# A change to a kernel

A Trainium2 kernel in Tile for eight cores. Each change is traced through the code before it is run; then its result is given, and at the end why.

## The inputs

From the reference program:

~~~python
D_MODEL = 2048
BATCH = 1
SEQ = 256
DEPTH = 1
MIX_WIDTH = D_MODEL
ATTN_WIDTH = MIX_WIDTH // 2
N_ATTN_HEADS = 8
HEAD_DIM = ATTN_WIDTH // N_ATTN_HEADS
ROT_DIM = HEAD_DIM // 4
ROPE_THETA = 500000.0
MOBA_BLOCK = 256
MOBA_TOPK = 3
Q_CHUNK = 32
REC_WIDTH = MIX_WIDTH - ATTN_WIDTH
N_REC_BLOCKS = 16
REC_BLOCK_DIM = REC_WIDTH // N_REC_BLOCKS
CONV_WIDTH = 4
RGLRU_C = 8.0
IN_COLS = 3 * ATTN_WIDTH + 2 * REC_WIDTH
D_FF = ((8 * D_MODEL // 3 + 127) // 128) * 128
FFN_HALF = 0.5
EPS = 1e-6
kernel_name = "macaron_moba_rglru_hybrid_layer"
_drawn_inputs = setup_float32
def setup_float32(seed: int = 0) -> dict:
    key = jax.random.key(0)
    ks = jax.random.split(key, 32)
    f32 = jnp.float32
    L = DEPTH
    def nrm(k, shape, scale):
        return jax.random.normal(k, shape, f32) * scale
    def gain(k, n):
        return 1.0 + 0.05 * jax.random.normal(k, (L, n), f32)
    a0 = jax.random.uniform(ks[13], (L, REC_WIDTH), f32, 0.9, 0.999)
    return {
        "x": nrm(ks[0], (BATCH, SEQ, D_MODEL), 1.0),
        "ffn1_pre_g": gain(ks[1], D_MODEL),
        "ffn1_w_gate_up": nrm(ks[2], (L, D_MODEL, 2 * D_FF), D_MODEL ** -0.5),
        "ffn1_w_down": nrm(ks[3], (L, D_FF, D_MODEL), D_FF ** -0.5),
        "ffn1_post_g": gain(ks[4], D_MODEL),
        "mix_pre_g": gain(ks[5], D_MODEL),
        "w_in": nrm(ks[6], (L, D_MODEL, IN_COLS), D_MODEL ** -0.5),
        "conv_w": nrm(ks[7], (L, CONV_WIDTH, REC_WIDTH), CONV_WIDTH ** -0.5),
        "conv_b": nrm(ks[8], (L, REC_WIDTH), 0.01),
        "rg_w_a": nrm(ks[9], (L, N_REC_BLOCKS, REC_BLOCK_DIM, REC_BLOCK_DIM), REC_BLOCK_DIM ** -0.5),
        "rg_b_a": nrm(ks[10], (L, REC_WIDTH), 0.01),
        "rg_w_x": nrm(ks[11], (L, N_REC_BLOCKS, REC_BLOCK_DIM, REC_BLOCK_DIM), REC_BLOCK_DIM ** -0.5),
        "rg_b_x": nrm(ks[12], (L, REC_WIDTH), 0.01),
        "rg_lambda": jnp.log(a0) - jnp.log1p(-a0),
        "attn_out_g": gain(ks[14], ATTN_WIDTH),
        "rec_out_g": gain(ks[15], REC_WIDTH),
        "w_out": nrm(ks[16], (L, MIX_WIDTH, D_MODEL), MIX_WIDTH ** -0.5),
        "mix_post_g": gain(ks[17], D_MODEL),
        "ffn2_pre_g": gain(ks[18], D_MODEL),
        "ffn2_w_gate_up": nrm(ks[19], (L, D_MODEL, 2 * D_FF), D_MODEL ** -0.5),
        "ffn2_w_down": nrm(ks[20], (L, D_FF, D_MODEL), D_FF ** -0.5),
        "ffn2_post_g": gain(ks[21], D_MODEL),
    }
def setup_float32(seed=0):
    import zlib
    import numpy as np
    out = dict(_drawn_inputs(seed))
    spreads = {}
    factors = {'conv_b': 3.109, 'rg_b_a': 42.243, 'rg_b_x': 26.089, 'ffn2_post_g': 3.493}
    for name, (base, spread) in spreads.items():
        noise = np.random.default_rng([zlib.crc32(name.encode()), seed]).standard_normal(out[name].shape)
        drawn = base * np.exp(spread * noise) if base else spread * noise
        out[name] = __import__('jax').numpy.asarray(drawn.astype(out[name].dtype))
    for name, factor in factors.items():
        out[name] = (out[name] * factor).astype(out[name].dtype)
    return out
def setup_inputs():
    return {k: jnp.asarray(v).astype(jnp.bfloat16) for k, v in setup_float32(0).items()}
~~~

## The kernel

This version passes the check below. Lines that stand in the diff are not repeated here, as marked.

~~~python
import numpy as np
import ml_dtypes
from contextlib import ExitStack
import concourse.bass as bass
from concourse import mybir
C8 = ("core_a", "core_b", "hbm")
BF = mybir.dt.bfloat16
F32 = mybir.dt.float32
I32 = mybir.dt.int32
# ... lines 10 to 15 stand in the diff
    return {
        "ffn1_w_down": (None, C8, None),
        "ffn2_w_down": (None, C8, None),
        "w_out": (None, None, C8),
        "conv_w": (None, None, C8),
        "conv_b": (None, C8),
        "rg_w_a": (None, C8, None, None),
        "rg_b_a": (None, C8),
        "rg_w_x": (None, C8, None, None),
        "rg_b_x": (None, C8),
        "rg_lambda": (None, C8),
        "attn_out_g": (None, C8),
# ... lines 28 to 34 stand in the diff
    for m in range(16):
# ... lines 36 to 63 stand in the diff
        sp = es.enter_context(tc.sbuf_pool(name="scr", bufs=2))
        pp = es.enter_context(tc.psum_pool(name="ps", bufs=1))
        ep = tc.alloc_tile_pool(name="early", bufs=1)
        def bank(dt=F32):
            return pp.tile([128, 512 if dt == F32 else 1024], dt, tag="b", bufs=6, name="bk")
# ... lines 69 to 85 stand in the diff
        warm = ep.tile([128, 512], BF, name="warm")
# ... lines 87 to 92 stand in the diff
        Y.dma_start(xt[0][:, 0:1024], x0[0:128, 0:1024])
        Y.dma_start(vg[:], vec("ffn1_pre_g"))
        Y.dma_start(xt[0][:, 1024:2048], x0[0:128, 1024:2048])
        GU = {1: [], 2: []}
        def load_gu(n, k):
            W = ins[f"ffn{n}_w_gate_up"][0].rearrange("(k p) (t c) -> p k t c", p=128, t=2)
# ... lines 99 to 161 stand in the diff
        hAB = [ap.tile([128, 8, 16, 16], BF, name=f"hAB{h}") for h in range(2)]
        mg = two([128, 8, 258], BF, "mg")
        yr = two([128, 256], BF, "yr")
        fin = [hAB[h][:].rearrange("p r k a -> p r (k a)") for h in range(2)]
        shared = [t[:] for hh in recv for t in hh]
        shared += [t[:] for l in (mg, yr, hAB) for t in l]
        cc = es.enter_context(tc.collective(replica_groups=GROUPS, shared_outs=shared, sems=20))
        nsem = [0]
        def xfer(out, in_, **kw):
            s = cc.sems[nsem[0]]
            nsem[0] += 1
            inc = cc.remote_dma_broadcast_einops(out, in_, remote_sem=s, **kw)
            cc.wait_inc(s, inc, acquire=[out])
        A2A = "R (S a) f -> S (R a) f"
        def newton(v, shape, pool, tag, iters=2):
            y = pool.tile(shape, F32, tag=tag + "y", name="rsy")
            t = pool.tile(shape, F32, tag=tag + "t", name="rst")
            V.tensor_scalar(y.bitcast(I32)[:], v.bitcast(I32)[:], -0.5, 1597463007.0, ALU.mult, ALU.add)
            for _ in range(iters):
                V.tensor_tensor(t[:], y[:], y[:], ALU.mult)
                V.scalar_tensor_tensor(t[:], t[:], -0.5, v[:], ALU.mult, ALU.mult)
                V.scalar_tensor_tensor(y[:], t[:], 1.5, y[:], ALU.add, ALU.mult)
# ... lines 184 to 190 stand in the diff
        wps = bank()
        for _ in range(7):
            T.matmul(wps[:], warm[:, 0:128], warm[:], start=True, stop=True)
        hT = [ep.tile([128, 16, 128], BF, name=f"hT1_{h}") for h in range(2)]
        g1 = cp.tile([128, 16], F32, name="g1")
        def x_in(h, q):
            tp = sbank(BF)
            for k in range(4):
                kk = 4 * q + k
                T.transpose(tp[:, 128 * k:128 * k + 128], xt[h][:, 128 * kk:128 * kk + 128], ident[:])
            V.tensor_tensor(
                hT[h][:, 4 * q:4 * q + 4, :], tp[:, 0:512].rearrange("p (k t) -> p k t", k=4),
                g1[:, 4 * q:4 * q + 4].unsqueeze(2).broadcast_to([128, 4, 128]), ALU.mult)
        vps = sbank(BF)
        T.transpose(vps[:, 0:16], vg[:], ident[0:16, 0:16])
        V.tensor_copy(g1[:], vps[:, 0:16])
        for q in range(4):
            x_in(0, q)
        def gu_mm(w, hsrc, k, banks):
            st, en = k == 0, k == 15
            b0, b1, b2 = banks
            plan = []
            for t in range(2):
# ... lines 214 to 234 stand in the diff
                    if cols == 256:
                        V.tensor_tensor(gs.rearrange("p (j t) -> p j t", j=2), g.rearrange("p (j t) -> p j t", j=2),
                                        rbc[0:parts].unsqueeze(1).broadcast_to([parts, 2, 128]), ALU.mult)
# ... lines 238 to 283 stand in the diff
            S.activation(sq2[:], xnew[:].rearrange("p k a -> p (k a)"), ACT.Square)
# ... lines 285 to 291 stand in the diff
            yield
        def ffn1_norm(h):
            ps = sbank()
            for k in range(16):
# ... lines 296 to 389 stand in the diff
        n1 = ffn1_norm(1)
        ep.release()
        mp = tc.alloc_tile_pool(name="mix", bufs=2, reuse_waits="tile")
        xrb = mp.tile([128, 260], BF, bufs=1, name="xrb")
        V.memset(xrb[:, 0:3], 0.0)
        hrec = mp.tile([128, 256], F32, bufs=1, name="hrec")
        qk, vt = [], []
        v3 = lambda o: o.rearrange("p (r a) -> p r a", r=8)
        def proj(h, s, out):
            for k in range(16):
                T.matmul(v3(out), win[s][:, k, :], hAB[h][:, :, k, :], start=k == 0, stop=k == 15)
        def mixer(h):
            t0 = 128 * h
            msg = ap.tile([128, 258], BF, name=f"msg{h}")
            bx = bank()
            proj(h, 3, bx[:, 0:128])
            S.copy(xrb[:, 3 + t0:3 + t0 + 128], bx[:, 0:128])
            yield
            bqk = bank()
            proj(h, 0, bqk[:, 0:128])
            bc = bank()
            for j in range(4):
                T.matmul(bc[:, 0:128], cdg[:, j, :], xrb[:, t0 + j:t0 + j + 128], start=j == 0, stop=j == 3)
            xcb = mp.tile([128, 128], BF, tag="xcb", name="xcb")
            S.activation(xcb[:], bc[:, 0:128], ACT.Identity, bias=cbias)
            xc = mp.tile([128, 128], F32, tag="xc", name="xc")
            V.tensor_scalar(xc[:], bc[:, 0:128], cbias, None, ALU.add)
            proj(h, 1, bqk[:, 128:256])
# ... lines 418 to 423 stand in the diff
            tr = mp.tile([128, 2, 128], F32, tag="tr", name="tr")
            for i in range(2):
                S.activation(tr[:, i, :], bgt[:, 128 * i:128 * i + 128], ACT.Tanh, scale=0.5, bias=bh[:, i:i + 1])
            tv = mp.tile([128, 128], F32, tag="tv", name="tv")
            av = mp.tile([128, 128], F32, tag="av", name="av")
# ... lines 429 to 454 stand in the diff
                T.matmul(bs[:, 0:128], qkb[:, 0, :], qk[0][:, 1, :], start=True, stop=True)
            T.matmul(bs[:, t0:t0 + 128], ident[:], mask, start=True, stop=False)
            T.matmul(bs[:, t0:t0 + 128], qkb[:, 0, :], qkb[:, 1, :], start=False, stop=True)
            sc = 128.0 ** -0.5
            mx = mp.tile([128, 4], F32, tag="mx", name="mx")
            V.tensor_reduce(mx[:, 0:1], bs[:, 0:nk], AX.X, ALU.max)
# ... lines 461 to 489 stand in the diff
            sqr = mp.tile([128, 128], BF, tag="sqr", name="sqr")
            S.activation(sqr[:], rc[:], ACT.Square)
            V.tensor_scalar(msg[:, 128:256], rc[:], grc, None, ALU.mult)
            bo = bank()
            for b in range(h + 1):
                T.matmul(bo[:, 0:128], vt[b][:], pT[:, 128 * b:128 * b + 128], start=b == 0, stop=b == h)
# ... lines 496 to 501 stand in the diff
            V.tensor_copy(msg[:, 256:258], st[:, 0:2])
            xfer(mg[h][:], msg[:], repeat="R p f -> S p R f")
            yield
        def out_proj(h):
            bo = bank()
            for i in range(2):
                for r in range(8):
                    T.matmul(bo[:, 256 * i:256 * i + 256], mg[h][:, r, 128 * i:128 * i + 128], wout[:, 8 * i + r, :],
# ... lines 510 to 517 stand in the diff
            V.scalar_tensor_tensor(yb[:], bo[:, 256:512], ry[:, 1:2], ya[:], ALU.mult, ALU.add)
# ... lines 519 to 535 stand in the diff
        next(n0)
        next(n0)
        next(n0)
        out_proj(1)
        n1 = mix_norm(1)
        hid2 = []
        for h in range(2):
            bks = [bank() for _ in range(3)]
            for k in range(16):
                for f in gu_mm(GU[2][k], hAB[h][:, :, k, :], k, bks):
# ... lines 546 to 601 stand in the diff
~~~

## The check

Each version is built for the chip and then run in the instruction-level simulator with its race detector on. The run must end, and the outputs must be finite and agree with the reference within bounds. A version can fail by a data race, a semaphore race, a deadlock, NaN or inf, wrong values, a read of memory that it has not written, or a refusal by the build. The simulator fills memory that was never written with NaN and refuses most reads of bytes that still belong to an earlier tile. Tile gives a tile its slot at its first write; tiles of one tag take their slots in the order in which the code first writes them, while other ready work may be reordered; a deadlock over slots is found when the kernel is built.

## Change 1, to the kernel above

~~~diff
--- before.py
+++ after.py
@@ -10,6 +10,7 @@
 ACT = mybir.ActivationFunctionType
 ALU = mybir.AluOpType
 AX = mybir.AxisListType
+ENG = mybir.EngineType
 EPS = 1e-6
 GROUPS = [list(range(8))]
 def input_shard_spec():
@@ -28,7 +29,7 @@
         "rec_out_g": (None, C8),
     }
 def _consts():
-    cb = np.zeros((128, 512), np.float32)
+    cb = np.zeros((128, 576), np.float32)
     cb[:, 0:128] = 1.0 / 2048
     q = np.arange(128)
     cb[:, 128:256] = np.where(q[None, :] > q[:, None], -1e30, 0.0)
@@ -36,28 +37,29 @@
         cb[m + 16, 256 + m] = -1.0
         cb[m, 256 + 16 + m] = 1.0
     for p in range(128):
-        cb[p, 288 + p % 16] = 0.5
-    cb[:, 336] = 1.0 / 1024
-    cf = np.zeros((128, 768), np.float32)
+        cb[p, 288 + p % 16] = 1.0
+        cb[p, 304 + 8 * (p % 16) + 7] = 1.0
+    for c in range(8):
+        cb[c, 440 + c:568:8] = 1.0
+    cb[:, 570] = 1.0 / 1024
+    cs = np.zeros((32, 512), np.float32)
     inv = 500000.0 ** (-np.arange(0, 32, 2, dtype=np.float32) / np.float32(32))
     ang = np.arange(256, dtype=np.float32)[None, :] * inv.astype(np.float32)[:, None]
-    cf[0:32, 0:256] = np.concatenate([np.cos(ang), np.cos(ang)], 0)
-    cf[0:32, 256:512] = np.concatenate([np.sin(ang), np.sin(ang)], 0)
-    t = np.arange(128) % 16
-    cf[:, 512:640] = (t[:, None] == t[None, :]) / 2048.0
-    cf[:, 640:768] = 1.0
-    cb[:, 304:320] = cb[:, 288:304]
-    cb[:, 288:304] = 0.0
-    return cb.astype(ml_dtypes.bfloat16), cf
+    cs[:, 0:256] = np.concatenate([np.cos(ang), np.cos(ang)], 0)
+    cs[:, 256:512] = np.concatenate([np.sin(ang), np.sin(ang)], 0)
+    t = np.arange(128) // 8
+    ct = ((t[:, None] == t[None, :]) / 2048.0).astype(np.float32)
+    return cb.astype(ml_dtypes.bfloat16), cs, ct
 def kernel(tc, ins, outs):
     nc = tc.nc
     V, S, T, G, Y = nc.vector, nc.scalar, nc.tensor, nc.gpsimd, nc.sync
     pid = nc.sync.partition_id()
-    cb_np, cf_np = _consts()
+    cb_np, cs_np, ct_np = _consts()
     cb_d = nc.inline_tensor(cb_np, name="cbf16")
-    cf_d = nc.inline_tensor(cf_np, name="cf32")
+    cs_d = nc.inline_tensor(cs_np, name="cossin")
+    ct_d = nc.inline_tensor(ct_np, name="ctok")
     with ExitStack() as es:
-        es.enter_context(tc.manual_schedule(engines={mybir.EngineType.PE}))
+        es.enter_context(tc.manual_schedule(engines={ENG.PE, ENG.Activation, ENG.DVE, ENG.Pool}))
         wp = es.enter_context(tc.sbuf_pool(name="wts", bufs=1))
         cp = es.enter_context(tc.sbuf_pool(name="cst", bufs=1))
         ap = es.enter_context(tc.sbuf_pool(name="act", bufs=1))
@@ -69,17 +71,20 @@
         def sbank(dt=F32):
             return pp.tile([128, 512 if dt == F32 else 1024], dt, tag="s", bufs=2, name="sbk")
         dmas = []
-        def wload(out, in_):
+        def wload(out, in_, depth=3):
             d = Y.dma_start(out, in_)
-            if len(dmas) >= 3:
+            if len(dmas) >= depth:
                 tc.add_manual_dep(
-                    d.ins, dmas[-3].ins.name,
+                    d.ins, dmas[-depth].ins.name,
                     mybir.DependencyInfo(mybir.DependencyClass.Sync, mybir.DependencyReason.DATA),
                     reason="few loads in flight",
                 )
             dmas.append(d)
             return d
+        def lnexp_tables():
+            S.add_instruction(mybir.InstLoadActFuncSet(name=nc.get_next_instruction_name(), ins=[], outs=[], act_func_set_id=6))
         vec = lambda n: ins[n].rearrange("o (k p) -> (o k) p", p=128)
+        lnexp_tables()
         ident = cp.tile([128, 128], BF, name="ident")
         G.memset(ident[:], 0.0)
         G.affine_select(ident[:], ident[:], pattern=[[-1, 128]], compare_op=ALU.not_equal, fill=1.0, base=0, channel_multiplier=1)
@@ -87,6 +92,11 @@
         V.memset(warm[:], 0.0)
         epst = cp.tile([128, 1], F32, name="epst")
         V.memset(epst[:], EPS)
+        dumt = cp.tile([128, 1], F32, name="dumt")
+        onef = cp.tile([128, 128], F32, name="onef")
+        V.memset(onef[:], 1.0)
+        def touch(f):
+            S.activation(dumt[:], epst[:], f)
         xt = [ep.tile([128, 2048], BF, tag="xt", bufs=2, name="xt") for h in range(2)]
         x0 = ins["x"][0]
         vg = cp.tile([16, 128], BF, name="vg1")
@@ -99,63 +109,59 @@
             w = wp.tile([128, 2, 688], BF, tag="wgu", bufs=16, name="wgu")
             wload(w[:], W[:, k, :, bass.ds(pid * 688, 688)])
             GU[n].append(w)
-        KW = [128, 128, 128, 128, 112, 128]
-        wd = [wp.tile([128, 6, 512], BF, name=f"wd{c}") for c in range(4)]
-        for c in range(4):
-            G.memset(wd[c][64:128, 5, :], 0.0)
+        wd = [wp.tile([128, 5, 512], BF, name=f"wd{c}") for c in range(4)]
+        wdt = wp.tile([48, 2048], BF, name="wdt")
         def load_d(n):
             W = ins[f"ffn{n}_w_down"][0]
+            wload(wdt[:], W[640:688, :])
             for c in range(4):
-                cs = slice(512 * c, 512 * c + 512)
-                wload(wd[c][:, 0:4, :], W[0:512, cs].rearrange("(j p) f -> p j f", p=128))
-                wload(wd[c][0:112, 4, :], W[512:624, cs])
-                wload(wd[c][0:64, 5, :], W[624:688, cs])
+                wload(wd[c][:], W[0:640, 512 * c:512 * c + 512].rearrange("(j p) f -> p j f", p=128))
         load_gu(1, 0)
         load_gu(1, 1)
         wload(xt[1][:], x0[128:256, :])
         for k in range(2, 16):
             load_gu(1, k)
         load_d(1)
-        xo = cp.tile([32, 2048], BF, name="xo")
-        for h in range(2):
-            wload(xo[16 * h:16 * h + 16, :], x0[bass.ds(pid * 16 + 128 * h, 16), :])
         win = [wp.tile([128, 16, 128], BF, name=f"win{s}") for s in range(5)]
         WI = ins["w_in"][0].rearrange("(k p) (s c) -> p k s c", p=128, s=5)
-        for s in (3, 0, 1, 4, 2):
+        xo = cp.tile([32, 2048], BF, name="xo")
+        for i, s in enumerate((3, 0, 1, 4, 2)):
             for b in range(2):
                 wload(win[s][:, 8 * b:8 * b + 8], WI[:, 8 * b:8 * b + 8, s, bass.ds(pid * 128, 128)])
+            if i == 0:
+                for h in range(2):
+                    wload(xo[16 * h:16 * h + 16, :], x0[bass.ds(pid * 16 + 128 * h, 16), :], 4)
         wout = wp.tile([128, 16, 256], BF, name="wout")
         WO = ins["w_out"][0].rearrange("(k p) c -> p k c", p=128)
         for b in range(4):
             wload(wout[:, 4 * b:4 * b + 4], WO[:, 4 * b:4 * b + 4])
-        cf = cp.tile([128, 768], F32, name="cf")
-        cb = cp.tile([128, 512], BF, name="cb")
+        cb = cp.tile([128, 576], BF, name="cb")
+        cs = cp.tile([32, 512], F32, name="cs")
+        ct = cp.tile([128, 128], F32, name="ct")
         par = cp.tile([128, 128], BF, name="par")
         G.memset(par[:], 0.0)
         wab = cp.tile([128, 2, 128], BF, name="wab")
         G.memset(wab[:], 0.0)
-        G.dma_start(cf[:], cf_d[:, :])
-        G.dma_start(cb[:], cb_d[:, :])
         for i, n in enumerate(["ffn1_post_g", "mix_pre_g", "mix_post_g", "ffn2_pre_g"]):
             G.dma_start(par[16 * i:16 * i + 16, :], vec(n))
         G.dma_start(par[80:84, :], ins["conv_w"][0])
         for i, n in enumerate(["conv_b", "rg_b_a", "rg_b_x", "rg_lambda", "attn_out_g", "rec_out_g"]):
             G.dma_start(par[84 + i:85 + i, :], ins[n][:, :])
+        G.dma_start(cb[:], cb_d[:, :])
         for i, n in enumerate(["rg_w_a", "rg_w_x"]):
             for b in range(2):
                 G.dma_start(wab[64 * b:64 * b + 64, i, 64 * b:64 * b + 64], ins[n][0, b])
-        gfin = cp.tile([128, 256], BF, name="gfin")
-        for c in range(8):
-            G.dma_start(gfin[16 * c:16 * c + 16, :],
-                        ins["ffn2_post_g"][:, 256 * c:256 * c + 256].broadcast_to([16, 256]))
+        G.dma_start(cs[:], cs_d[:, :])
+        G.dma_start(ct[:], ct_d[:, :])
+        gf8 = cp.tile([8, 256], BF, name="gf8")
+        G.dma_start(gf8[:], ins["ffn2_post_g"].rearrange("o (c f) -> (o c) f", c=8))
         ones = cb[:, 0:128]
         mask = cb[:, 128:256]
         rotm = cb[0:32, 256:288]
-        sel = cb[:, 304:320]
-        selL = cb[:, 304:336]
-        selR = cb[:, 288:320]
-        onec = cb[:, 336:337]
-        onef = cf[:, 640:768]
+        sel = cb[:, 288:304]
+        spread = lambda c: cb[:, 311 - c:439 - c]
+        rep8 = cb[0:8, 440:568]
+        onec = cb[:, 570:571]
         def two(shape, dt, name):
             return [ap.tile(shape, dt, name=f"{name}{h}") for h in range(2)]
         recv = [[ap.tile([128, 1024], BF, name=f"rv{h}{c}") for c in range(2)] for h in range(2)]
@@ -184,7 +190,6 @@
             return y
         def act_rsqrt(src, shape, tag, scale=1.0):
             l = sp.tile(shape, F32, tag=tag, name="lnt")
-            S.add_instruction(mybir.InstLoadActFuncSet(name=nc.get_next_instruction_name(), ins=[], outs=[], act_func_set_id=6))
             S.activation(l[:], src, ACT.Ln, scale=scale, bias=epst[:])
             S.activation(l[:], l[:], ACT.Exp, scale=-0.5)
             return l
@@ -214,21 +219,18 @@
                 for j in range(4):
                     o = 256 * t + 128 * (j % 2)
                     plan.append(((b0, b1)[j // 2][:, o:o + 128], w[:, t, 128 * j:128 * j + 128], t == 0 and j % 2 == 0))
-            plan.append((b2[0:112, 0:128], w[:, 0, 512:624], True))
-            plan.append((b2[0:112, 128:256], w[:, 1, 512:624], False))
+            plan.append((b2[:, 0:128], w[:, 0, 512:640], True))
+            plan.append((b2[:, 128:256], w[:, 1, 512:640], False))
             return [(lambda o=o, lw=lw, f=f: T.matmul(o, lw, hsrc, start=st and f, stop=en, skip_group_check=True))
                     for o, lw, f in plan]
         def gu_tail(ws, hsrc, bk):
-            return [(lambda k=k, t=t: T.matmul(bk[64 * t:64 * t + 64, 256:384], ws[k][:, t, 624:688], hsrc(k), start=False,
+            return [(lambda k=k, t=t: T.matmul(bk[64 * t:64 * t + 48, 256:384], ws[k][:, t, 640:688], hsrc(k), start=False,
                                                stop=k == 15, skip_group_check=True, tile_position=(0, 64 * t)))
                     for k in range(16) for t in range(2)]
-        def ffn_evict(n, h, banks, rbc):
+        def ffn_evict(h, banks, rbc):
             b0, b1, b2 = banks
             hid = ap.tile([128, 6, 128], BF, tag=f"hid{h}", name="hid")
-            V.memset(hid[64:128, 5, :], 0.0)
             def glu(g, u, out, parts, cols, mid=None):
-                th = sp.tile([128, 256], F32, tag="th", bufs=3, name="th")
-                th = th[0:parts, 0:cols]
                 if rbc is not None:
                     gs = sp.tile([128, 256], F32, tag="gs", bufs=3, name="gs")
                     gs = gs[0:parts, 0:cols]
@@ -238,46 +240,61 @@
                     else:
                         V.tensor_tensor(gs, g, rbc[0:parts], ALU.mult)
                     g = gs
-                S.activation(th, g, ACT.Tanh, scale=0.5)
-                m = th if mid is None else mid
-                V.scalar_tensor_tensor(m, th, 1.0, g, ALU.add, ALU.mult)
-                V.tensor_tensor(out, m, u, ALU.mult)
-            for bi, bk in ((0, b0), (1, b1)):
-                glu(bk[:, 0:256], bk[:, 256:512], hid[:, 2 * bi:2 * bi + 2, :].rearrange("p j t -> p (j t)"), 128, 256)
-            glu(b2[0:112, 0:128], b2[0:112, 128:256], hid[0:112, 4, :], 112, 128)
+                if mid is None:
+                    th = sp.tile([128, 256], F32, tag="th", bufs=3, name="th")
+                    mid = th[0:parts, 0:cols]
+                S.activation(mid, g, ACT.Silu)
+                yield
+                V.tensor_tensor(out, mid, u, ALU.mult)
+                yield
             th2 = sp.tile([128, 128], F32, tag="th2", bufs=1, name="th2")
-            glu(b2[0:64, 256:384], b2[64:128, 256:384], hid[0:64, 5, :], 64, 128, th2[64:128, :])
+            gl = [glu(bk[:, 0:256], bk[:, 256:512], hid[:, 2 * bi:2 * bi + 2, :].rearrange("p j t -> p (j t)"), 128, 256)
+                  for bi, bk in ((0, b0), (1, b1))]
+            gl.append(glu(b2[:, 0:128], b2[:, 128:256], hid[:, 4, :], 128, 128))
+            gl.append(glu(b2[0:48, 256:384], b2[64:112, 256:384], hid[0:48, 5, :], 48, 128, th2[64:112, :]))
+            next(gl[0])
+            for i in range(4):
+                if i < 3:
+                    next(gl[i + 1])
+                next(gl[i])
             return hid
         parts = {}
-        def down(n, h, hid, c, scale, insert=None):
+        def down(h, hid, c, scale, insert=None, act=True):
             if c % 2 == 0:
                 parts[h] = sp.tile([128, 1024], BF, tag="part", bufs=3, name="part")
             bk = bank()
             for j in range(6):
-                kw = KW[j]
-                T.matmul(bk[:], hid[0:kw, j, :], wd[c][0:kw, j, :], start=j == 0, stop=j == 5)
+                if j < 5:
+                    T.matmul(bk[:], hid[:, j, :], wd[c][:, j, :], start=j == 0, stop=False)
+                else:
+                    T.matmul(bk[:], hid[0:48, 5, :], wdt[:, 512 * c:512 * c + 512], start=False, stop=True)
                 if insert and j == 2:
                     insert()
             o = parts[h][:, 512 * (c % 2):512 * (c % 2) + 512]
-            if c % 2 == 0:
+            if not (act and c % 2 == 1):
                 V.tensor_scalar(o, bk[:], scale if scale is not None else 1.0, None, ALU.mult)
             else:
                 S.activation(o, bk[:], ACT.Copy, scale=scale if scale is not None else 1.0)
+            if c % 2 == 1:
                 xfer(recv[h][c // 2][:], parts[h][:], rearrange=A2A)
         bck = lambda t: t[:].unsqueeze(1).broadcast_to([128, 16, 16])
         bca = lambda col: col.unsqueeze(2).broadcast_to([128, 16, 16])
-        def stats(sq):
+        def stats(sq, pool_pow):
             ps = sbank()
             for k in range(16):
                 T.matmul(ps[:, 0:16], ones, sq[:, 16 * k:16 * k + 16], start=k == 0, stop=k == 15)
-            return act_rsqrt(ps[:, 0:16], [128, 16], "lnn")
-        def norm_chain(fps, fview, gview, oview, gpre, xres, xnew, hout):
+            if not pool_pow:
+                return act_rsqrt(ps[:, 0:16], [128, 16], "lnn")
+            l = sp.tile([128, 16], F32, tag="lnn", name="lnt")
+            V.tensor_scalar(l[:], ps[:, 0:16], EPS, None, ALU.add)
+            return newton(l, [128, 16], sp, "nn")
+        def norm_chain(fps, fview, gview, oview, gpre, xres, xnew, hout, pool_pow):
             sq = sp.tile([128, 256], BF, tag="sq", name="sq")
             S.activation(sq[:], fps, ACT.Square)
             fg = sp.tile([128, 16, 16], F32, tag="fg", name="fg")
             V.tensor_tensor(oview(fg), fview, gview, ALU.mult)
             yield
-            r = stats(sq)
+            r = stats(sq, pool_pow)
             V.tensor_tensor(fg[:], fg[:], bck(r), ALU.mult)
             V.tensor_tensor(xnew[:], fg[:], xres[:], ALU.add)
             sq2 = sp.tile([128, 256], BF, tag="sq", name="sq")
@@ -285,7 +302,7 @@
             hg = sp.tile([128, 16, 16], F32, tag="hg", bufs=1, name="hg")
             V.tensor_tensor(hg[:], xnew[:], bca(gpre), ALU.mult)
             yield
-            r2 = stats(sq2)
+            r2 = stats(sq2, pool_pow)
             hm = sp.tile([128, 16, 16], BF, tag="hm", name="hm")
             V.tensor_tensor(hm[:], hg[:], bck(r2), ALU.mult)
             xfer(hout[:], hm[:], repeat="R p k a -> S p R k a")
@@ -296,94 +313,114 @@
                 T.matmul(ps[:, 16 * k:16 * k + 16], recv[h][k // 8][:, 128 * (k % 8):128 * (k % 8) + 128], sel,
                          start=True, stop=True)
             yield from norm_chain(ps[:, 0:256], ps[:, 0:256].rearrange("p (k a) -> p k a", k=16), bca(gpost1[:]),
-                                  lambda t: t[:], gmixpre, xres_[h], x1[h], hAB[h])
+                                  lambda t: t[:], gmixpre, xres_[h], x1[h], hAB[h], h == 1)
         def mix_norm(h):
             jr = lambda v: v.rearrange("p (r j) a -> p j r a", j=2)
             ps = sbank()
             for j in range(2):
                 T.matmul(ps[:, 128 * j:128 * j + 128], yr[h][:, 128 * j:128 * j + 128], ident[:], start=True, stop=True)
             yield from norm_chain(ps[:, 0:256], ps[:, 0:256].rearrange("p (j r a) -> p j r a", j=2, r=8), jr(bca(gmixpost)),
-                                  lambda t: jr(t[:]), g2pre, x1[h], x2[h], hAB[h])
+                                  lambda t: jr(t[:]), g2pre, x1[h], x2[h], hAB[h], False)
+        rtok, rbc = [], []
+        def x_stats(h):
+            ssq = sp.tile([128, 2], F32, tag="ssq", name="ssq")
+            junk = sp.tile([128, 1024], BF, tag="part", bufs=3, name="junk")
+            for i in range(2):
+                S.activation(junk[:], xt[h][:, 1024 * i:1024 * i + 1024], ACT.Square, accum_out=ssq[:, i:i + 1])
+            l = sp.tile([128, 1], F32, tag="ssl", name="ssl")
+            S.activation(l[:], ssq[:, 0:1], ACT.Identity, bias=ssq[:, 1:2])
+            r = cp.tile([128, 1], F32, name=f"rtok{h}")
+            S.activation(r[:], l[:], ACT.Ln, scale=1.0 / 2048, bias=epst[:])
+            S.activation(r[:], r[:], ACT.Exp, scale=-0.5)
+            dg = sp.tile([128, 128], F32, tag="dg", name="dg")
+            S.activation(dg[:], ident[:], ACT.Copy, scale=r[:])
+            rtok.append(r)
+            yield
+            ps = sbank()
+            T.matmul(ps[:, 0:128], onef[:], dg[:], start=True, stop=True)
+            rb = cp.tile([128, 128], F32, name=f"rbc{h}")
+            V.tensor_copy(rb[:], ps[:, 0:128])
+            rbc.append(rb)
+            yield
+        prm = cp.tile([128, 128], F32, name="prm")
+        gpost1 = cp.tile([128, 16], F32, name="gpost1")
+        spm = cp.tile([128, 4], F32, name="spm")
+        m4 = cp.tile([128, 1], F32, name="m4")
+        bh = cp.tile([128, 2], F32, name="bh")
+        cdg = cp.tile([128, 4, 128], BF, name="cdg")
+        gfin = cp.tile([128, 256], F32, name="gfin")
+        xres_ = [cp.tile([128, 16, 16], F32, name=f"xres{h}") for h in range(2)]
+        gmixpre, gmixpost, g2pre = prm[:, 16:32], prm[:, 32:48], prm[:, 48:64]
+        cbias, gat, grc = prm[:, 84:85], prm[:, 88:89], prm[:, 89:90]
+        def params():
+            pps = sbank(BF)
+            T.transpose(pps[:, 0:128], par[:], ident[:])
+            V.tensor_copy(prm[:], pps[:, 0:128])
+            lam = prm[:, 87:88]
+            V.tensor_scalar(spm[:, 0:1], lam, -1.0, None, ALU.mult)
+            V.tensor_tensor(spm[:, 1:2], spm[:, 0:1], lam, ALU.min)
+            S.activation(spm[:, 1:2], spm[:, 1:2], ACT.Exp)
+            S.activation(spm[:, 2:3], spm[:, 1:2], ACT.Ln, bias=1.0)
+            touch(ACT.Silu)
+            V.tensor_scalar(spm[:, 0:1], spm[:, 0:1], 0.0, None, ALU.max)
+            V.tensor_scalar(gpost1[:], prm[:, 0:16], 0.5, None, ALU.mult)
+            V.tensor_scalar(bh[:], prm[:, 85:87], 0.5, None, ALU.mult)
+            for j in range(4):
+                V.tensor_scalar(cdg[:, j, :], ident[:], prm[:, 80 + j:81 + j], None, ALU.mult)
+            V.tensor_tensor(spm[:, 0:1], spm[:, 0:1], spm[:, 2:3], ALU.add)
+            V.tensor_scalar(m4[:], spm[:, 0:1], -4.0, None, ALU.mult)
         gub = [[bank() for _ in range(3)] for _ in range(2)]
         lag = []
+        def fill(n):
+            for f in lag[:n]:
+                f()
+            del lag[:n]
+        xs0 = x_stats(0)
+        next(xs0)
         for k in range(16):
             for f in gu_mm(GU[1][k], hT[0][:, k, :], k, gub[0]):
                 f()
             if 2 <= k < 6:
                 x_in(1, k - 2)
+            if k == 6:
+                xs1 = x_stats(1)
+                next(xs1)
+                next(xs0)
+            if k == 10:
+                next(xs1)
+            if k == 13:
+                params()
             lag += gu_mm(GU[1][k], hT[1][:, k, :], k, gub[1])
             if k >= 4:
-                for f in lag[:7]:
-                    f()
-                del lag[:7]
+                fill(7)
         lag += gu_tail(GU[1], lambda k: hT[1][:, k, :], gub[1][2])
         for f in gu_tail(GU[1], lambda k: hT[0][:, k, :], gub[0][2]):
             f()
-        rtok, rbc = [], []
-        for h in range(2):
-            ssq = sp.tile([128, 2], F32, tag="ssq", name="ssq")
-            junk = sp.tile([128, 1024], BF, tag="part", bufs=3, name="junk")
-            for i in range(2):
-                S.activation(junk[:], xt[h][:, 1024 * i:1024 * i + 1024], ACT.Square, accum_out=ssq[:, i:i + 1])
-            V.tensor_tensor(ssq[:, 0:1], ssq[:, 0:1], ssq[:, 1:2], ALU.add)
-            r = cp.tile([128, 1], F32, name=f"rtok{h}")
-            S.activation(r[:], ssq[:, 0:1], ACT.Ln, scale=1.0 / 2048, bias=epst[:])
-            S.activation(r[:], r[:], ACT.Exp, scale=-0.5)
-            dg = sp.tile([128, 128], F32, tag="dg", name="dg")
-            V.tensor_scalar(dg[:], ident[:], r[:], None, ALU.mult)
-            ps = sbank()
-            T.matmul(ps[:, 0:128], onef, dg[:], start=True, stop=True)
-            rb = cp.tile([128, 128], F32, name=f"rbc{h}")
-            V.tensor_copy(rb[:], ps[:, 0:128])
-            rtok.append(r)
-            rbc.append(rb)
-        pps = sbank(BF)
-        T.transpose(pps[:, 0:128], par[:], ident[:])
-        prm = cp.tile([128, 128], F32, name="prm")
-        V.tensor_copy(prm[:], pps[:, 0:128])
-        gpost1 = cp.tile([128, 16], F32, name="gpost1")
-        V.tensor_scalar(gpost1[:], prm[:, 0:16], 0.5, None, ALU.mult)
-        gmixpre, gmixpost, g2pre = prm[:, 16:32], prm[:, 32:48], prm[:, 48:64]
-        lam = prm[:, 87:88]
-        spm = cp.tile([128, 4], F32, name="spm")
-        V.tensor_scalar(spm[:, 0:1], lam, -1.0, None, ALU.mult)
-        V.tensor_tensor(spm[:, 1:2], spm[:, 0:1], lam, ALU.min)
-        V.tensor_scalar(spm[:, 0:1], spm[:, 0:1], 0.0, None, ALU.max)
-        S.activation(spm[:, 1:2], spm[:, 1:2], ACT.Exp)
-        S.activation(spm[:, 2:3], spm[:, 1:2], ACT.Ln, bias=1.0)
-        V.tensor_tensor(spm[:, 0:1], spm[:, 0:1], spm[:, 2:3], ALU.add)
-        m4 = cp.tile([128, 1], F32, name="m4")
-        V.tensor_scalar(m4[:], spm[:, 0:1], -4.0, None, ALU.mult)
-        bh = cp.tile([128, 2], F32, name="bh")
-        V.tensor_scalar(bh[:], prm[:, 85:87], 0.5, None, ALU.mult)
-        cbias, gat, grc = prm[:, 84:85], prm[:, 88:89], prm[:, 89:90]
-        cdg = cp.tile([128, 4, 128], BF, name="cdg")
-        for j in range(4):
-            V.tensor_scalar(cdg[:, j, :], ident[:], prm[:, 80 + j:81 + j], None, ALU.mult)
-        hid = [ffn_evict(1, 0, gub[0], rbc[0][:])]
-        for f in lag[:34]:
-            f()
-        del lag[:34]
-        for c in range(4):
-            down(1, 0, hid[0], c, rtok[0][:])
-            n = 8 if c < 3 else len(lag)
-            for f in lag[:n]:
-                f()
-            del lag[:n]
-        hid.append(ffn_evict(1, 1, gub[1], rbc[1][:]))
-        xps = sbank(BF)
-        for k in range(16):
-            T.transpose(xps[:, 32 * k:32 * k + 32], xo[:, 128 * k:128 * k + 128], ident[0:32, 0:32])
-        xres_ = [cp.tile([128, 16, 16], F32, name=f"xres{h}") for h in range(2)]
-        for h in range(2):
-            V.tensor_copy(xres_[h][:], xps[:, 0:512].rearrange("p (k a) -> p k a", k=16)[:, :, 16 * h:16 * h + 16])
+        hid = [ffn_evict(0, gub[0], rbc[0][:])]
+        fill(36)
+        down(0, hid[0], 0, rtok[0][:])
+        fill(24)
+        down(0, hid[0], 1, rtok[0][:])
+        fill(len(lag))
+        hid.append(ffn_evict(1, gub[1], rbc[1][:]))
+        lnexp_tables()
+        down(0, hid[0], 2, rtok[0][:])
+        down(0, hid[0], 3, rtok[0][:])
         x1 = [cp.tile([128, 16, 16], F32, name=f"x1_{h}") for h in range(2)]
         x2 = [cp.tile([128, 16, 16], F32, name=f"x2_{h}") for h in range(2)]
+        def own_x():
+            xps = sbank(BF)
+            for k in range(16):
+                T.transpose(xps[:, 32 * k:32 * k + 32], xo[:, 128 * k:128 * k + 128], ident[0:32, 0:32])
+            for h in range(2):
+                V.tensor_copy(xres_[h][:], xps[:, 0:512].rearrange("p (k a) -> p k a", k=16)[:, :, 16 * h:16 * h + 16])
         n0 = ffn1_norm(0)
-        down(1, 1, hid[1], 0, rtok[1][:])
-        down(1, 1, hid[1], 1, rtok[1][:], lambda: next(n0))
-        down(1, 1, hid[1], 2, rtok[1][:], lambda: next(n0))
-        down(1, 1, hid[1], 3, rtok[1][:], lambda: next(n0))
+        own_x_n0 = lambda: (own_x(), next(n0))
+        down(1, hid[1], 0, rtok[1][:])
+        down(1, hid[1], 1, rtok[1][:], own_x_n0)
+        down(1, hid[1], 2, rtok[1][:], lambda: next(n0))
+        down(1, hid[1], 3, rtok[1][:], lambda: next(n0))
+        touch(ACT.Exp)
         for k in range(16):
             load_gu(2, k)
         load_d(2)
@@ -418,6 +455,10 @@
             qkb = mp.tile([128, 2, 128], BF, bufs=1, name=f"qk{h}")
             S.copy(qkb[:].rearrange("p s t -> p (s t)"), bqk[:, 0:256])
             qk.append(qkb)
+            cos = cs[:, t0:t0 + 128].unsqueeze(1).broadcast_to([32, 2, 128])
+            sin = cs[:, 256 + t0:256 + t0 + 128].unsqueeze(1).broadcast_to([32, 2, 128])
+            ro = mp.tile([32, 2, 2, 128], F32, tag="ro", bufs=1, name="ro")
+            V.tensor_tensor(ro[:, 0], bqk[0:32, 0:256].rearrange("p (s t) -> p s t", s=2), cos, ALU.mult)
             bgt = bank()
             for i in range(2):
                 T.matmul(bgt[:, 128 * i:128 * i + 128], wab[:, i, :], xcb[:], start=True, stop=True)
@@ -429,26 +470,23 @@
             S.activation(tv[:], tr[:, 0, :], ACT.Tanh, scale=m4[:], bias=m4[:])
             S.activation(av[:], tr[:, 0, :], ACT.Exp, scale=m4[:], bias=m4[:])
             yield
-            cos = cf[0:32, t0:t0 + 128].unsqueeze(1).broadcast_to([32, 2, 128])
-            sin = cf[0:32, 256 + t0:256 + t0 + 128].unsqueeze(1).broadcast_to([32, 2, 128])
             bg = bank()
+            T.matmul(bg[0:32, 256:512], rotm, qkb[0:32].rearrange("p s t -> p (s t)"), start=True, stop=True)
+            V.tensor_tensor(ro[:, 1], bg[0:32, 256:512].rearrange("p (s t) -> p s t", s=2), sin, ALU.mult)
+            V.tensor_tensor(qkb[0:32], ro[:, 0], ro[:, 1], ALU.add)
             proj(h, 4, bg[:, 0:128])
-            T.matmul(bgt[0:32, 256:512], rotm, qkb[0:32].rearrange("p s t -> p (s t)"), start=True, stop=True)
-            ro = mp.tile([32, 2, 2, 128], F32, tag="ro", bufs=1, name="ro")
-            V.tensor_tensor(ro[:, 0], bqk[0:32, 0:256].rearrange("p (s t) -> p s t", s=2), cos, ALU.mult)
-            V.tensor_tensor(ro[:, 1], bgt[0:32, 256:512].rearrange("p (s t) -> p s t", s=2), sin, ALU.mult)
-            V.tensor_tensor(qkb[0:32], ro[:, 0], ro[:, 1], ALU.add)
             gr = mp.tile([128, 128], F32, tag="gr", name="gr")
             S.copy(gr[:], bg[:, 0:128])
             gq = mp.tile([128, 128], F32, tag="gq", name="gq")
             G.tensor_tensor(gq[:], gr[:], gr[:], ALU.mult)
             G.tensor_scalar(gq[:], gq[:], 0.044715, 1.0, ALU.mult, ALU.add)
             G.tensor_tensor(gq[:], gq[:], gr[:], ALU.mult)
-            yield
-            bv = bank()
-            proj(h, 2, bv[:, 0:128])
-            vT = mp.tile([128, 128], BF, tag="vT", name="vT")
-            S.copy(vT[:], bv[:, 0:128])
+            w2 = mp.tile([128, 128], F32, tag="w2", name="w2")
+            V.scalar_tensor_tensor(w2[:], tv[:], -1.0, tv[:], ALU.add, ALU.mult)
+            uv = mp.tile([128, 128], F32, tag="uv", name="uv")
+            V.scalar_tensor_tensor(uv[:], tr[:, 1, :], 1.0, xc[:], ALU.add, ALU.mult)
+            V.scalar_tensor_tensor(uv[:], tv[:], -0.5 * 2.0 ** 0.5, uv[:], ALU.mult, ALU.mult)
+            yield
             nk = 128 * (h + 1)
             bs = bank()
             if h == 1:
@@ -461,29 +499,28 @@
             V.tensor_scalar(mx[:, 1:2], mx[:, 0:1], -sc, None, ALU.mult)
             pf = mp.tile([128, 256], F32, tag="pf", bufs=1, name="pf")
             S.activation(pf[:, 0:nk], bs[:, 0:nk], ACT.Exp, scale=sc, bias=mx[:, 1:2], accum_out=mx[:, 2:3])
-            w2 = mp.tile([128, 128], F32, tag="w2", name="w2")
-            V.scalar_tensor_tensor(w2[:], tv[:], -1.0, tv[:], ALU.add, ALU.mult)
-            uv = mp.tile([128, 128], F32, tag="uv", name="uv")
-            V.scalar_tensor_tensor(uv[:], tr[:, 1, :], 1.0, xc[:], ALU.add, ALU.mult)
-            V.scalar_tensor_tensor(uv[:], tv[:], -0.5 * 2.0 ** 0.5, uv[:], ALU.mult, ALU.mult)
-            yield
+            rm = newton(w2, [128, 128], mp, "rm")
+            V.tensor_tensor(uv[:], uv[:], rm[:], ALU.mult)
+            bv = bank()
+            proj(h, 2, bv[:, 0:128])
+            vT = mp.tile([128, 128], BF, tag="vT", name="vT")
+            S.copy(vT[:], bv[:, 0:128])
+            V.reciprocal(mx[:, 3:4], mx[:, 2:3])
+            pb = mp.tile([128, 256], BF, tag="pb", name="pb")
+            V.tensor_scalar(pb[:, 0:nk], pf[:, 0:nk], mx[:, 3:4], None, ALU.mult)
+            V.tensor_tensor_scan(hrec[:, t0:t0 + 128], av[:], uv[:], 0.0 if h == 0 else hrec[:, t0 - 1:t0], ALU.mult, ALU.add)
+            S.activation(gq[:], gq[:], ACT.Tanh, scale=0.7978845608028654)
+            yield
+            bt = bank(BF)
+            for b in range(h + 1):
+                T.transpose(bt[:, 128 * b:128 * b + 128], pb[:, 128 * b:128 * b + 128], ident[:])
+            pT = mp.tile([128, 256], BF, tag="pT", name="pT")
+            S.copy(pT[:, 0:nk], bt[:, 0:nk])
             bvt = sbank(BF)
             T.transpose(bvt[:, 0:128], vT[:], ident[:])
             vb = mp.tile([128, 128], BF, bufs=1, name=f"v{h}")
             V.tensor_copy(vb[:], bvt[:, 0:128])
             vt.append(vb)
-            V.reciprocal(mx[:, 3:4], mx[:, 2:3])
-            pb = mp.tile([128, 256], BF, tag="pb", name="pb")
-            V.tensor_scalar(pb[:, 0:nk], pf[:, 0:nk], mx[:, 3:4], None, ALU.mult)
-            bt = bank(BF)
-            for b in range(h + 1):
-                T.transpose(bt[:, 128 * b:128 * b + 128], pb[:, 128 * b:128 * b + 128], ident[:])
-            pT = mp.tile([128, 256], BF, tag="pT", name="pT")
-            S.copy(pT[:, 0:nk], bt[:, 0:nk])
-            rm = newton(w2, [128, 128], mp, "rm")
-            V.tensor_tensor(uv[:], uv[:], rm[:], ALU.mult)
-            V.tensor_tensor_scan(hrec[:, t0:t0 + 128], av[:], uv[:], 0.0 if h == 0 else hrec[:, t0 - 1:t0], ALU.mult, ALU.add)
-            S.activation(gq[:], gq[:], ACT.Tanh, scale=0.7978845608028654)
             V.scalar_tensor_tensor(gq[:], gq[:], 1.0, gr[:], ALU.add, ALU.mult)
             rc = mp.tile([128, 128], F32, tag="rc", name="rc")
             V.scalar_tensor_tensor(rc[:], gq[:], 0.5, hrec[:, t0:t0 + 128], ALU.mult, ALU.mult)
@@ -496,6 +533,7 @@
             sqa = mp.tile([128, 128], BF, tag="sqr", name="sqa")
             S.activation(sqa[:], bo[:, 0:128], ACT.Square)
             V.tensor_scalar(msg[:, 0:128], bo[:, 0:128], gat, None, ALU.mult)
+            yield
             st = sbank()
             T.matmul(st[:, 0:1], sqa[:], onec, start=True, stop=True)
             T.matmul(st[:, 1:2], sqr[:], onec, start=True, stop=True)
@@ -510,8 +548,7 @@
                              start=r == 0, stop=r == 7)
             tot = mp.tile([128, 2], F32, tag="tot", name="tot")
             V.tensor_reduce(tot[:], mg[h][:, :, 256:258].rearrange("p r s -> p s r"), AX.X, ALU.add)
-            V.tensor_scalar(tot[:], tot[:], EPS, None, ALU.add)
-            ry = newton(tot, [128, 2], mp, "ry")
+            ry = act_rsqrt(tot[:], [128, 2], "ry")
             ya = mp.tile([128, 256], F32, tag="ya", bufs=1, name="ya")
             S.activation(ya[:], bo[:, 0:256], ACT.Copy, scale=ry[:, 0:1])
             yb = mp.tile([128, 256], BF, tag="yb", name="yb")
@@ -519,17 +556,20 @@
             xfer(yr[h][:], yb[:], rearrange=A2A)
         m0, m1 = mixer(0), mixer(1)
         next(m0)
-        next(n1)
         next(m0)
         next(n1)
         next(m0)
         next(n1)
         next(m0)
         next(m0)
+        next(n1)
+        next(m0)
         next(m1)
         next(m1)
         next(m1)
         next(m1)
+        next(m1)
+        lnexp_tables()
         out_proj(0)
         next(m1)
         n0 = mix_norm(0)
@@ -546,56 +586,57 @@
                     f()
                 if h == 0 and k in (3, 5, 7):
                     next(n1)
+                if h == 0 and k == 8:
+                    touch(ACT.Silu)
             for f in gu_tail(GU[2], lambda k: hAB[h][:, :, k, :], bks[2]):
                 f()
-            hid2.append(ffn_evict(2, h, bks, None))
+            hid2.append(ffn_evict(h, bks, None))
+        lnexp_tables()
         mp.release()
         fp = es.enter_context(tc.sbuf_pool(name="fin", bufs=2, reuse_waits="tile"))
+        gps = sbank()
+        T.matmul(gps[:, 0:256], rep8, gf8[:], start=True, stop=True)
+        V.tensor_scalar(gfin[:], gps[:, 0:256], 0.5, None, ALU.mult)
         xf = []
+        xz = fp.tile([128, 16, 136], BF, bufs=1, name="xz")
+        G.memset(xz[:], 0.0)
         for h in range(2):
-            xz = fp.tile([128, 16, 48], BF, tag="xz", name="xz")
-            V.memset(xz[:], 0.0)
-            V.tensor_copy(xz[:, :, 16:32], x2[h][:])
+            G.tensor_copy(xz[:].rearrange("p k (a c) -> p k a c", c=8)[:, :, 0:16, 7], x2[h][:])
             ps = sbank()
-            for k in range(16):
-                cg, kk = k // 2, k % 2
-                c, e = cg // 2, cg % 2
-                T.matmul(ps[32 * c:32 * c + 32, 256 * e + 128 * kk:256 * e + 128 * kk + 128],
-                         xz[:, k, 16 * (1 - e):16 * (1 - e) + 32], ident[:], start=True, stop=True, tile_position=(0, 32 * c))
-            t = fp.tile([128, 256], F32, tag="xft", name="xft")
-            S.copy(t[:], ps[:, 0:256])
+            for kk in range(2):
+                for c in range(8):
+                    T.matmul(ps[:, 128 * kk:128 * kk + 128], xz[:, 2 * c + kk, 7 - c:135 - c], ident[:],
+                             start=c == 0, stop=c == 7)
             xq = fp.tile([128, 256], F32, tag="xfs", name="xfs")
-            V.tensor_tensor(xq[:], ps[:, 256:512], t[:], ALU.add)
+            S.copy(xq[:], ps[:, 0:256])
             xf.append(xq)
         def finish(h):
             bf_ = bank()
-            for c in range(4):
-                for e in range(2):
-                    cg = 2 * c + e
-                    T.matmul(bf_[32 * c:32 * c + 32, 0:256], (selL, selR)[e], recv[h][cg // 4][:, 256 * (cg % 4):256 * (cg % 4) + 256],
-                             start=e == 0, stop=e == 1, tile_position=(0, 32 * c))
+            for c in range(8):
+                T.matmul(bf_[:, 0:256], spread(c), recv[h][c // 4][:, 256 * (c % 4):256 * (c % 4) + 256],
+                         start=c == 0, stop=c == 7)
             jk = fp.tile([128, 256], BF, tag="jk", name="jk")
             fs = fp.tile([128, 1], F32, tag="fs", name="fs")
             S.activation(jk[:], bf_[:, 0:256], ACT.Square, accum_out=fs[:])
             fg = fp.tile([128, 256], F32, tag="fgf", name="fgf")
-            V.scalar_tensor_tensor(fg[:], bf_[:, 0:256], 0.5, gfin[:], ALU.mult, ALU.mult)
+            V.tensor_tensor(fg[:], bf_[:, 0:256], gfin[:], ALU.mult)
             yield
             bst = sbank()
-            T.matmul(bst[:, 0:1], cf[:, 512:640], fs[:], start=True, stop=True)
+            T.matmul(bst[:, 0:1], ct[:], fs[:], start=True, stop=True)
             rf = act_rsqrt(bst[:, 0:1], [128, 1], "lnf")
             ob = fp.tile([128, 256], BF, tag="ob", name="ob")
             V.scalar_tensor_tensor(ob[:], fg[:], rf[:], xf[h][:], ALU.mult, ALU.add)
             xfer(fin[h], ob[:], repeat="R p f -> S p R f")
-            od = outs[0][0][128 * h:128 * h + 128].rearrange("(r a) (c f) -> c a r f", r=8, c=8)
-            for c in range(8):
-                (nc.sync if c % 2 == 0 else nc.scalar).dma_start(od[c], fin[h][16 * c:16 * c + 16, :, :])
+            od = outs[0][0][128 * h:128 * h + 128].rearrange("(r a) (c f) -> (a c) r f", r=8, c=8)
+            for i in range(2):
+                (nc.sync, nc.scalar)[i if h else 0].dma_start(od[:, 4 * i:4 * i + 4], fin[h][:, 4 * i:4 * i + 4, :])
             yield
         for c in range(4):
-            down(2, 0, hid2[0], c, None)
+            down(0, hid2[0], c, None)
         f0 = finish(0)
-        down(2, 1, hid2[1], 0, None)
-        down(2, 1, hid2[1], 1, None, lambda: next(f0))
-        down(2, 1, hid2[1], 2, None, lambda: next(f0))
-        down(2, 1, hid2[1], 3, None)
+        down(1, hid2[1], 0, None)
+        down(1, hid2[1], 1, None, lambda: next(f0))
+        down(1, hid2[1], 2, None, lambda: next(f0))
+        down(1, hid2[1], 3, None)
         for _ in finish(1):
             pass
~~~

### Trace

1. Inventory, in diff order.
 - Constants: `cb` 576 wide, `cs` [32,512], `ct` [128,128]. `manual_schedule` now covers PE, Activation, DVE and Pool.
 - `wload` gains `depth`; new `lnexp_tables`, `touch`/`dumt` and `onef`.
 - `wd` becomes [128,5,512] plus `wdt` [48,2048]; `xo` loads later; new `gf8`, `spread`, `rep8`.
 - FFN: split 640+48, Silu in a staggered `glu`, new `down`. `stats` may use `newton`.
 - `x_stats`, `params` and `own_x` become functions emitted inside the loops. Generator calls are re-timed.
 - Mixer segments are reordered. `out_proj` uses `act_rsqrt`.
 - Final layout: `xz` [128,16,136], partition = 8a+c, two output DMAs per half.

2. Constants. Row p has a one at column 311+8(p%16). `spread(c)` starts at 311-c, so that one is its column 8a+c.
 - c=0 covers 311..438 and c=7 covers 304..431. The largest one is at 431; neither `sel` (288..303) nor `rep8` (440 on) is touched.
 - `rep8` has row c set where m%8==c, so `gfin[8a+c]` is gain chunk c times 0.5.
 - `onec` at 570 lies beyond 567. `ct` joins equal p//8 with 1/2048. The layouts agree.

3. Scale factors. The old GLU made (1+tanh(g/2))·g·u, which is 2·silu·u, and `sel` was 0.5. Now Silu gives half of that and `sel` is 1.0. `gpost1` keeps 0.5. In `finish` the 0.5 moved into `gfin`. Products are unchanged, and EPS meets the same mean square.

4. 640+48 split. `b2[:, 0:128]` is the start=True matmul at k=0 and writes all four quadrants, so bits are clear over the whole bank.
 - Are the tail's bits right with start=False at `256:384`? Outputs 0:48 and 64:112 lie in quadrants 0-1 and 2-3, on columns nobody else writes. The first tail matmul overwrites and later ones add; the Trainium skill's PSUM page gives that per quadrant and column.
 - `hid[0:48, 5, :]` is written by the last `glu`, and `down` reads exactly `hid[0:48, 5, :]` against 48 rows of `wdt`. Rows 48..127 of that slice are never read, so dropping the memset is harmless.
 - `th2[64:112]` pairs with PSUM `b2[64:112]`.

5. `glu` generators. Each has two yields. Calls: gl0; (gl1, gl0), (gl2, gl1), (gl3, gl2), gl3. That is two each, with no StopIteration. `th` has at most two live of three slots.

6. Lag count. Each `gu_mm` returns 8+2=10, so 160, plus 32 tail entries = 192. k=4..15 runs 84, leaving 108 = 36+24+48. `fill(len(lag))` empties it before `ffn_evict(1, ...)`, so no accumulation is read early.

7. Can four program-ordered engines block on a slot? That needs a tile whose last access, read or write, is emitted with or after the write that wants its slot.
 - Tag "b": the six `gub` banks follow `wps`. `down(0, hid[0], 0)` takes a bank after `ffn_evict(0, ...)` has emitted all reads of `gub[0]`. In the mixer bx; bqk, bc, bgt; bg; bs, bv; bt, bo are each read before their yield.
 - Tag "s": `x_stats` takes its bank only in its second part and copies it out there. `own_x` reads `xps` out before `next(n0)`. `norm_chain` reads `ps` before its first yield. None is held over a yield.
 - "part": two junk tiles, then parts handed to `xfer` in order. "hg" has one slot, but each norm generator finishes before the next reaches it.
 - No such inversion appears.

8. Generator counts. `mixer` has six yields: after xrb, av, uv, the gq Tanh, `msg[:, 0:128]` and the transfer. m0 gets 5+1=6 calls. m1 gets 5 before `out_proj(0)` and one after. n1 gets three, the last before the first `next(m1)`, so `hAB[1]` is sent before `proj` reads it. `own_x` precedes n0's second part, which reads `xres_`. `rtok` and `rbc` append in order 0, 1: `next(xs0)` at k=6 precedes the second `next(xs1)` at k=10.

9. Mixer reorder. rotm reads raw `qkb[0:32]`, then DVE overwrites it, then bs uses it in the next segment. PE write, DVE read and the later `proj(h, 4, bg[:, 0:128])` share bank bg; Tile tracks same-bank pairs, so `proj` waits for the DVE read. Its start clears bits only, on finished data. `rm` multiplies `uv` before the scan. `vt.append(vb)` precedes the bo matmuls.

10. Activation tables. `act_rsqrt` lost its own load. Loads now stand at the start, after the second FFN1 evict, before `out_proj(0)` and after the FFN2 evicts. n1 uses `newton` while Tanh is in use. The Trainium skill says the back end puts a load before any activation needing one, so misplaced loads cost time.

11. New operands. ACT Copy with `scale=r[:]` and Identity with `bias=ssq[:, 1:2]` are [128,1] pointers. `newton` on `l` [128,16] is an SBUF fp32 tile, bitcast as before. `G.tensor_copy` reads `x2` and writes `xz`, both SBUF. `xz` is fully memset, and the copy fills positions 8a+7 of 136. The window 7-c..134-c puts them at 8a+c, with k=2c+kk giving feature 256c+128kk. The second h overwrites the same positions after the PE reads, a tracked dependency. The two groups in one bank are sequential.

12. Output. "(a c)" merges, since 8·256 = 2048 is the row pitch: 128 steps of 256. `fin` partition 8a+c and slot R match token 16R+a. The h=1 ACT DMA stands last on that queue.

13. Cross-core reuse. A peer's `finish(h)` writes `hAB[h]` only after `recv[h]` from every core, which follows that core's evict and hence its gate matmuls. Mixer msg follows all `proj` reads, including `proj(h, 2)`, and guards mix_norm's rewrite. Transfers number 4+2+2+2+2+4+2=18 of 20 semaphores.

14. Space. `cf` gave 3072 bytes back; `cs`, `ct` and `onef` take 3072. `cb`, `gf8` and the wider `gfin` add 128+512+512. `wdt` takes what `wd` freed, 4096. Growth is near 1.5 KiB in the constants; the total cannot be formed.

15. Weighing. No fault was followed to failure. The riskiest new access is the strided rewrite of single-slot `xz` on Pool, closed by Tile's dependency on the PE reads; next is the fixed order on four engines, closed by step 7. What remains open is the unseen wait placement inside the collective helper and the space total. The forecast is a pass.

Verdict before the run: it passes the check (chance of passing: 82 in 100).

### Result

The version passed the check.

## Why change 1 passed

A near version read memory that it had not written, or went out of bounds:

~~~text
concourse.bass_interp.WorkerFailure: Worker process crashed during simulation: 1 (exit code 1), 2 (exit code 1), 3 (exit code 1), 4 (exit code 1), 5 (exit code 1), 6 (exit code 1), 7 (exit code 1)
Worker 1 raised RuntimeError: Attempt to read data for sbuf tensor xz_2061 (id: 224) accessed memory that's potentially conflicting with
- xz_2039 (line 602, id: 222)
(The other workers' errors are in this exception's `raised`, and on stderr.)
~~~

From that version to this one:

~~~diff
--- before.py
+++ after.py
@@ -160,5 +160,5 @@
         rotm = cb[0:32, 256:288]
         sel = cb[:, 288:304]
-        spread = lambda c: cb[:, 311 - c - 7:439 - c - 7]
+        spread = lambda c: cb[:, 311 - c:439 - c]
         rep8 = cb[0:8, 440:568]
         onec = cb[:, 570:571]
@@ -599,8 +599,7 @@
         V.tensor_scalar(gfin[:], gps[:, 0:256], 0.5, None, ALU.mult)
         xf = []
+        xz = fp.tile([128, 16, 136], BF, bufs=1, name="xz")
+        G.memset(xz[:], 0.0)
         for h in range(2):
-            xz = fp.tile([128, 16, 136], BF, tag="xz", bufs=1, name="xz")
-            if h == 0:
-                G.memset(xz[:], 0.0)
             G.tensor_copy(xz[:].rearrange("p k (a c) -> p k a c", c=8)[:, :, 0:16, 7], x2[h][:])
             ps = sbank()
~~~

The easiest place to break is the second half's read of `xz`. The matmuls take `xz[:, 2 * c + kk, 7 - c:135 - c]`: 128 columns, of which the copy writes only 16, at positions 8a+7. The other 112 must hold the zeros of the memset.

Here `xz = fp.tile([128, 16, 136], BF, bufs=1, name="xz")` and `G.memset(xz[:], 0.0)` stand before `for h in range(2):`. Both halves therefore use one tile. The second `G.tensor_copy` rewrites exactly the positions of the first, so no stale value is left among the zeros, and Tile orders that rewrite behind the first half's PE reads of the same tile.

The near version called `fp.tile` inside the loop with `bufs=1` and cleared it only under `if h == 0:`. The second tile took the same slot but had only its copied positions written. Its first matmul also read positions between those, bytes that still belonged to the first tile. The message names that pair: a read of `xz_2061` conflicting with `xz_2039`. The other line that differs, `spread`, plays no part in this message: started seven columns early, it put chunk c at column 8a+c+7 instead of 8a+c, a separate fault in the values, and `finish` uses it only after these reads.

The deciding rule, from the check's statement and the message: a new tile in an old slot inherits no contents, and most reads of bytes that still belong to an earlier tile are refused, the read by these matmuls among them. What a chip would have read from that slot was not run.

The trace in hindsight. The forecast was right. Step 11 decided it: one fully memset `xz`, copied at 8a+7 and read at 7-c to 134-c, and step 15 named its rewrite as the riskiest access. One sentence of step 14 is false: "Growth is near 1.5 KiB in the constants". Its listed items are 128+512+512 = 1152 bytes, and `dumt` adds 4, about 1.13 KiB before any padding. The other counts hold: 192 lag entries with 108 left, six mixer yields, 18 of 20 semaphores. The pass settles step 15's open doubts on space and on the waits inside the collective helper: the space by the build, the waits in the simulator only.

To carry over. When a zero-padded tile is filled sparsely in a loop, check whether each trip calls `tile()` anew: a clear done only on the first trip serves later trips only if they use that same tile and rewrite the same positions.
